# A change to a kernel

A Trainium2 kernel in Tile. Each change is traced through the code before it is run; then its result is given, and at the end why.

## The inputs

From the reference program:

~~~python
D_MODEL = 1024
BATCH = 1
SEQ = 1024
DEPTH = 1
MEM_LEN = 256
D_S5 = D_MODEL
S5_CH_PER_GROUP = 16
S5_GROUPS = D_S5 // S5_CH_PER_GROUP
S5_STATE = 64
D_M2 = 2 * D_MODEL
M2_HEADDIM = 64
M2_HEADS = D_M2 // M2_HEADDIM
M2_GROUPS = 4
M2_STATE = 128
M2_CONV = 4
M2_CHUNK = 128
D_XBC = D_M2 + 2 * M2_GROUPS * M2_STATE
XA_HEADS = 4
XA_HEADDIM = 128
D_XA = XA_HEADS * XA_HEADDIM
N_BRANCH = 3
D_FF = 2816
FFN_CONV = 3
D_IN = D_S5 + D_M2 + D_XBC + M2_HEADS + D_XA + N_BRANCH * D_MODEL
EPS = 1e-6
kernel_name = "hybrid_s5_ssd_xattn_gated_merge_convffn"
~~~

The reference program's inputs, by name, type and shape:

~~~text
x: float32 [1, 1024, 1024]
mem: float32 [1, 256, 1024]
norm_mix: float32 [1, 1024]
w_in: float32 [1, 1024, 9760]
s5_lambda_re: float32 [1, 64, 64]
s5_lambda_im: float32 [1, 64, 64]
s5_log_dt: float32 [1, 64]
s5_b_re: float32 [1, 64, 64, 16]
s5_b_im: float32 [1, 64, 64, 16]
s5_c_re: float32 [1, 64, 16, 64]
s5_c_im: float32 [1, 64, 16, 64]
s5_d: float32 [1, 1024]
w_a_val: float32 [1, 1024, 1024]
w_a_gate: float32 [1, 1024, 1024]
m2_conv_w: float32 [1, 4, 3072]
m2_conv_b: float32 [1, 3072]
m2_dt_bias: float32 [1, 32]
m2_a_log: float32 [1, 32]
m2_d: float32 [1, 32]
m2_norm: float32 [1, 2048]
w_b: float32 [1, 2048, 1024]
norm_mem: float32 [1, 1024]
w_kv: float32 [1, 1024, 1024]
w_c: float32 [1, 512, 1024]
w_out: float32 [1, 1024, 1024]
norm_ffn: float32 [1, 1024]
w_up: float32 [1, 1024, 5632]
ffn_conv_w: float32 [1, 3, 5632]
ffn_conv_b: float32 [1, 5632]
w_down: float32 [1, 2816, 1024]
norm_final: float32 [1024]
~~~

## The kernel

This version passes the check below. Parts that the changes do not touch are left out, as marked.

~~~python
from collections import deque
from contextlib import ExitStack
import concourse.bass as bass
import concourse.tile as tile
from concourse import mybir
from concourse._compat import with_exitstack
F32 = mybir.dt.float32
F32R = mybir.dt.float32r
I32 = mybir.dt.int32
AF = mybir.ActivationFunctionType
ALU = mybir.AluOpType
AX = mybir.AxisListType
PSUM = bass.MemoryType.PSUM
DRAM = bass.MemoryType.DRAM
P = 128
T = 1024
D = 1024
HALF = 512
KD = D // P
MEM = 256
EPS = 1e-6
DFF = 2816
NFF = DFF // P
C_U, C_Z, C_X, C_DT, C_Q, C_G = 0, 1024, 3072, 6144, 6176, 6688
NCH = 8
GELU_C = 0.7978845608028654
LOG2E = 1.4426950408889634
MAGIC = 12582912.0
class InOrder:
    def __init__(self, tc, engine):
        self.tc, self.engine, self.on, self.prev = tc, engine, False, None
    def _put(self, r):
        if self.on and self.prev is not None:
            self.tc.add_manual_dep(r.ins, self.prev.name,
                                   mybir.DependencyInfo(mybir.DependencyClass.NoSync, mybir.DependencyReason.SCHED_ONLY),
                                   reason="order")
        self.prev = r.ins
    def __getattr__(self, name):
        f = getattr(self.engine, name)
        def put(*args, **kw):
            r = f(*args, **kw)
            self._put(r)
            return r
        return put
@with_exitstack
def hybrid_layer(ctx: ExitStack, tc: tile.TileContext, a: dict, out: bass.AP, dbg: dict):
    nc = tc.nc
    V, S, G, TE, SY = (InOrder(tc, e) for e in (nc.vector, nc.scalar, nc.gpsimd, nc.tensor, nc.sync))
    ctx.enter_context(nc.allow_non_contiguous_dma(reason="small parameter layouts"))
    x = a["x"][0]
    w_in = a["w_in"][0]
    def pool(name, bufs=1, side="left", space=None):
        kw = {} if space is None else {"space": space}
        if space is None:
            kw["reuse_waits"] = "tile"
            kw["side"] = side
        return tc.tile_pool(name=name, bufs=bufs, **kw)
    cp = ctx.enter_context(pool("const"))
    wp = ctx.enter_context(pool("weights"))
    ep = ctx.enter_context(pool("epi"))
    banks = ExitStack()
    ctx.callback(lambda: banks.close())
    def set_banks(name, n_g, n_s):
        nonlocal banks, pg, ps
        banks.close()
        banks = ExitStack()
        pg = banks.enter_context(pool("pg" + name, bufs=2, space=PSUM)) if n_g else None
        ps = banks.enter_context(pool("ps" + name, bufs=n_s, space=PSUM))
    pg = ps = None
    set_banks("0", 2, 4)
    dp = ctx.enter_context(pool("dram", space=DRAM))
    def dram(name, shape):
        return dp.tile(shape, F32, name=name)
    ident = cp.tile([P, P], F32, name="ident")
    tri = cp.tile([P, P], F32, name="tri")
    ones = cp.tile([P, P], F32, name="ones")
    G.memset(ones, 1.0)
    G.affine_select(out=ident, in_=ones, pattern=[[1, P]], compare_op=ALU.is_equal,
                    fill=0.0, base=0, channel_multiplier=-1)
    G.affine_select(out=tri, in_=ones, pattern=[[1, P]], compare_op=ALU.is_ge,
                    fill=0.0, base=0, channel_multiplier=-1)
    def tt(o, i0, i1, op, e=V):
        e.tensor_tensor(out=o, in0=i0, in1=i1, op=op)
    def ts(o, i0, s1, op0, s2=None, op1=None, e=V):
        if s2 is None:
            e.tensor_scalar(out=o, in0=i0, scalar1=s1, scalar2=None, op0=op0)
        else:
            e.tensor_scalar(out=o, in0=i0, scalar1=s1, scalar2=s2, op0=op0, op1=op1)
    def stt(o, i0, s, i1, op0, op1):
        V.scalar_tensor_tensor(out=o, in0=i0, scalar=s, in1=i1, op0=op0, op1=op1)
    def copy(o, i, scale=1.0):
        S.activation(out=o, in_=i, func=AF.Copy, scale=scale)
    def split_into(h, l, src, scale=None, e=V):
        copy(h, src, 1.0 if scale is None else scale)
        if scale is None:
            tt(l, src, h.bitcast(F32), ALU.subtract, e)
        else:
            stt(l, src, scale, h.bitcast(F32), ALU.mult, ALU.subtract)
    def bc(ap, n):
        return ap.unsqueeze(len(ap.shape)).to_broadcast(list(ap.shape) + [n])
    def rsqrt(dst, ss, n, scale, tp):
        v = tp.tile([P, n], F32, tag="rs_v", name="rs_v", bufs=2)
        w = tp.tile([P, n], F32, tag="rs_w", name="rs_w", bufs=2)
        yi = tp.tile([P, n], I32, tag="rs_i", name="rs_i", bufs=2)
# ... lines 105 to 127 left out
    RING, RAWS = 6, 3
    RATE_S5, RATE_ATT, RATE_SSD = 1.0, 2.0, 1.75
    SSD_LAG = (7, 1)
    S5_LAG = (2, 1.5, 2, 0.5, 2, 3.5)
    U_PLAIN, FF_PLAIN = 4, 3
    G_S5, G_ATT, G_SSD = range(0, 9), range(9, 13), range(13, 24)
    def win(c0, m=P):
        return ("p", "w_in", 0, KD, c0, m)
# ... lines 136 to 155 left out
    PRODS = {"P1": ("A11", "B11"), "P2": ("A12", "B21"), "P6": ("S2", "T2"), "P5": ("S1", "T1"),
             "P7": ("S3", "T3"), "P3": ("S4", "B22"), "P4": ("A22", "T4")}
    CUT, NK = [0, 4, 8, 11], NFF // 2
    NC = len(CUT) - 1
    D_POOL = {"S1", "S2", "S3", "S4"}
# ... lines 161 to 174 left out
    def w_raw():
# ... lines 176 to 186 left out
        t = wp.tile(shape, F32, tag="wr", name="wr", bufs=RAWS)
        SY.dma_start(out=t, in_=a[nm][0][r0:r0 + nk * P, c0:c0 + m].rearrange("(k p) c -> p k c", p=P))
        rawt[n, r] = t
    def raw(n, r):
        while (n, r) not in rawt:
            w_raw()
        return rawt[n, r]
    def w_ent():
# ... lines 195 to 197 left out
        if jb[0] == "w":
            if e == "A12":
                r1, r2 = raw(n, 0), raw(n, 1)
                sm = {k: wns[0].tile([P, 4, P], F32, tag="wS", name="wS", bufs=5) for k in ("S1", "S2", "S3", "S4")}
# ... lines 202 to 218 left out
        h = wp.tile(shape, F32R, tag="wh", name="wh", bufs=RING)
        l = wp.tile(shape, F32R, tag="wl", name="wl", bufs=RING)
        split_into(h, l, src, e=G if jobs[n] in on_pool else V)
        ready.append((n, e, h, l))
    def take(job, e, live=0):
        n, e_ = ents[pos["use"]]
        assert jobs[n] == job and e_ == e, (jobs[n], e_, job, e)
        while pos["ent"] < min(pos["use"] - live + RING, len(ents)):
            if jobs[ents[pos["ent"]][0]][0] == "w" and not wns:
                break
            w_ent()
        while pos["raw"] < min(pos["freed"] + RAWS, len(raw_list)):
            w_raw()
        pos["use"] += 1
        _, _, h, l = ready.pop(0)
        return h, l
# ... lines 235 to 238 left out
    def step():
        while side:
            try:
                n = next(side[0])
                return 1.0 if n is None else n
            except StopIteration:
                side.popleft()
        return 1.0
    def finish():
        while side:
            step()
    def delay(n, fn):
        late.append([n, fn])
    def tick():
        run = []
        for d in late:
            d[0] -= 1
        while late and late[0][0] <= 0:
            run.append(late.pop(0)[1])
        for fn in run:
            fn()
        pace["credit"] = min(pace["credit"] + pace["rate"], pace["rate"] + 0.5)
        while pace["credit"] > 0 and side:
            pace["credit"] -= step()
    def flush():
        while late:
            late.pop(0)[1]()
    def mm3(o, pairs, first=True, last=True, again=False):
        n = len(pairs)
        for i, (ah, al, bh, bl) in enumerate(pairs):
            TE.matmul(o, ah, bh, start=first and i == 0, stop=False, skip_group_check=again)
            TE.matmul(o, ah, bl, start=False, stop=False, skip_group_check=again)
            TE.matmul(o, al, bh, start=False, stop=last and i == n - 1, skip_group_check=again)
    def gemm_fm(job, mv, by_rows=False):
        nk, m = job[3], job[5]
        ne = nk // 4
        es = [take(job, e, live=e) for e in range(ne)]
        o = pg.tile([P, T], F32, tag="g", name="g")
        for n in range(2 * ne):
            hf, e = (n % 2, n // 2) if by_rows else (n // ne, n % ne)
            h, l = es[e]
            mm3(o[0:m, hf * HALF:(hf + 1) * HALF], [(h[:, k, :], l[:, k, :]) + mv(4 * e + k, hf) for k in range(4)],
                first=e == 0, last=e == ne - 1)
            tick()
        return o
    def gemm_first(js, mv):
        es = [[take(jb, e, live=2 * n + e) for e in range(2)] for n, jb in enumerate(js)]
        os_ = []
        for n in range(len(js)):
            os_.append(pg.tile([P, T], F32, tag="g", name="g") if n < 2 else
                       [ps.tile([P, HALF], F32, tag="s", name="g3") for hf in range(2)])
        for hf in range(2):
            for o, ws in zip(os_, es):
                for e, (h, l) in enumerate(ws):
                    mm3(o[hf] if isinstance(o, list) else o[:, hf * HALF:(hf + 1) * HALF],
                        [(h[:, k, :], l[:, k, :]) + mv(4 * e + k, hf) for k in range(4)], first=e == 0, last=e == 1)
                    tick()
        return os_
    def gemm_halves(job, mv, epi):
        nk, m = job[3], job[5]
        es = [take(job, e, live=e) for e in range(nk // 4)]
        for hf in range(2):
            o = pg.tile([P, HALF], F32, tag="gh", name="gh")
            for e, (h, l) in enumerate(es):
                mm3(o[0:m], [(h[:, k, :], l[:, k, :]) + mv(4 * e + k, hf) for k in range(4)],
                    first=e == 0, last=e == len(es) - 1)
                tick()
            epi(slice(hf * HALF, (hf + 1) * HALF), o[0:m])
    def wino_run(pairs, ops, epi, last=None):
        def prod(o, job, e, op, first):
            h, l = take(job, e)
            bh, bl = ops[op]
            mm3(o, [(h[:, k, :], l[:, k, :], bh[:, k, :], bl[:, k, :]) for k in range(4)], first=first, again=not first)
            tick()
        def sc():
            return wns[0].tile([P, HALF], F32, tag="sc", name="sc", bufs=3)
        lo, hi = slice(0, HALF), slice(HALF, T)
        TE.on = True
        for n, jb in enumerate(("w", p) for p in pairs):
            A, B, C, E = (ps.tile([P, HALF], F32, tag="s", name="w" + k) for k in "ABCE")
            s1, s2 = sc(), sc()
            keep = last is not None and n == len(pairs) - 1
            ua, ub = ((ep if keep else wns[0]).tile([P, T], F32, tag="ev" if keep else "uu", name=u, bufs=4)
                      for u in ("ua", "ub"))
            prod(A, jb, "A11", "B11", True)
            copy(s1, A)
            prod(B, jb, "A12", "B21", True)
            tt(ua[:, lo], s1, B, ALU.add)
            prod(C, jb, "S1", "T1", True)
            copy(ub[:, hi], C)
            prod(A, jb, "S2", "T2", False)
            copy(s2, A)
            prod(E, jb, "A22", "T4", True)
            copy(ub[:, lo], E)
            prod(C, jb, "S4", "B22", False)
            tt(ua[:, hi], s2, C, ALU.add)
            prod(A, jb, "S3", "T3", False)
            tt(ub[:, hi], ub[:, hi], A, ALU.add)
            tt(ub[:, lo], ub[:, lo], A, ALU.add)
            if keep:
                last.append((n, ua, ub))
            else:
                epi(n, ua, ub)
        TE.on = False
    def wino_prep(b0, b1, t12, t3, t4, tmp, spill=None):
        for k in range(4):
            e1, e2, e3 = tmp(), tmp(), tmp()
            b11, b12, b21, b22 = e1[:, 0:HALF], e1[:, HALF:T], e2[:, 0:HALF], e2[:, HALF:T]
            t1, t2 = e3[:, 0:HALF], e3[:, HALF:T]
            for o, (h, l), kk in ((b11, b0, k), (b12, b1, k), (b21, b0, 4 + k), (b22, b1, 4 + k)):
                tt(o, h[:, kk, :].bitcast(F32), l[:, kk, :].bitcast(F32), ALU.add, G if kk < 4 else V)
            if spill is not None:
                SY.dma_start(out=spill[k], in_=b12)
            tt(t1, b12, b11, ALU.subtract)
# ... lines 353 to 359 left out
    def wino_ops(b0, b1, t12, t3):
        def part(t, i):
            return tuple(x[:, 4 * i:4 * i + 4, :] for x in t)
        return {"B11": part(b0, 0), "B21": part(b0, 1), "T4": part(b1, 0), "B22": part(b1, 1),
                "T1": part(t12, 0), "T2": part(t12, 1), "T3": t3}
    def open_wn(es, side="left"):
        wns.append(es.enter_context(pool("wn", side=side)))
        es.callback(wns.clear)
    def stash4():
        t = [ep.tile([P, T], F32, tag="ev", name="t4", bufs=4) for _ in range(2)]
        return [t[k // 2][:, k % 2 * HALF:(k % 2 + 1) * HALF] for k in range(4)]
    def uu_tmp():
        return wns[0].tile([P, T], F32, tag="uu", name="uut", bufs=4)
    def gain_row(v, gp):
        t = gp if isinstance(gp, bass.AP) else gp.tile([P, D], F32, tag="gain", name="gain")
        SY.dma_start(out=t, in_=v.partition_broadcast(P))
        return t
    def norm_x(xt, gain, hp_, bufs):
        ss = cp.tile([P, 1], F32, tag="nss", name="nss", bufs=2)
        rs = cp.tile([P, 1], F32, tag="nrs", name="nrs", bufs=2)
        hx = hp_.tile([P, D], F32, tag="ev", name="hx", bufs=bufs)
        S.activation(out=hx, in_=xt, func=AF.Square, accum_out=ss)
        rsqrt(rs, ss, 1, 1.0 / D, cp)
        if gain is None:
            ts(hx, xt, rs, ALU.mult)
        else:
            stt(hx, xt, rs, gain, ALU.mult, ALU.mult)
        return hx
    def norm_T(hx, dh, dl):
        for kq in range(2):
            pt = ps.tile([P, 4, P], F32, tag="s", name="pt")
            for k in range(4):
                TE.transpose(pt[:, k, :], hx[:, (kq * 4 + k) * P:(kq * 4 + k + 1) * P], ident)
            split_into(dh[:, kq * 4:kq * 4 + 4, :], dl[:, kq * 4:kq * 4 + 4, :], pt)
    def hl_tile(pl, shape, bufs, tag="hl"):
        h = pl.tile(shape, F32R, tag=tag + "H", name=tag + "H", bufs=bufs)
        l = pl.tile(shape, F32R, tag=tag + "L", name=tag + "L", bufs=bufs)
        return h, l
    stage_a = ExitStack()
    hp = stage_a.enter_context(pool("hT", side="right"))
    hB = [hl_tile(hp, [P, KD, HALF], 2) for _ in range(2)]
    s5e = ExitStack()
    s5p = s5e.enter_context(pool("s5p"))
    a1 = ExitStack()
    open_wn(a1)
    htp = a1.enter_context(pool("hTw", side="right"))
    t12 = hl_tile(htp, [P, KD, HALF], 1, "t12")
    t3 = hl_tile(htp, [P, 4, HALF], 1, "t3")
    gmix = wns[0].tile([P, D], F32, tag="gm", name="gmix")
    xts = [(ep if i < 4 else wns[0]).tile([P, D], F32, tag="ev" if i < 4 else "uu", name="xt", bufs=4) for i in range(8)]
# ... lines 410 to 415 left out
    sqd = pg.tile([P, T], F32, tag="g", name="sqd")
    dgs = wns[0].tile([P, 4, P], F32, tag="sc", name="dgs", bufs=3)
    def x_sq(i, ss, c):
        S.activation(out=sqd, in_=xts[i], func=AF.Square, accum_out=ss[:, c:c + 1])
    def x_rs(n):
        return (cp.tile([P, n], F32, tag="nss" + t, name="nss" + t, bufs=2) for t in "01")
    def x_T(i):
        hf, ii = divmod(i, 4)
        o = slice(ii * P, ii * P + P)
        for kq in range(2):
            pt = ps.tile([P, 4, P], F32, tag="s", name="pt")
            for k in range(4):
                xk = xts[i][:, (kq * 4 + k) * P:(kq * 4 + k + 1) * P]
                if hf == 0:
                    TE.matmul(pt[:, k, :], xk, dgs[:, ii, :], start=True, stop=True)
                else:
                    TE.transpose(pt[:, k, :], xk, ident)
            split_into(hB[hf][0][:, kq * 4:kq * 4 + 4, o], hB[hf][1][:, kq * 4:kq * 4 + 4, o], pt)
    for e in (V, S, G, TE):
        e.on = True
    for b in range(2):
        ss, rs = x_rs(2)
# ... lines 438 to 448 left out
    for e in (V, S, G, TE):
        e.on = False
    ss, rs = x_rs(4)
    for i in range(4):
# ... lines 453 to 457 left out
    def mv_h(k, hf):
        return hB[hf][0][:, k, :], hB[hf][1][:, k, :]
    def columns(name, rows):
        n = sum(r.shape[0] for r in rows)
        st = ep.tile([P, P], F32, tag="ev", name="colst", bufs=4)
        o = 0
        for r in rows:
            SY.dma_start(out=st[o:o + r.shape[0], :], in_=r)
            o += r.shape[0]
        pt = ps.tile([P, P], F32, tag="s", name="colps")
        TE.transpose(pt[:, 0:n], st[0:n, :], ident[0:n, 0:n])
        t = cp.tile([P, n], F32, name=name)
        V.tensor_copy(t, pt[:, 0:n])
        return t
    def chan(v):
        return v.rearrange("(m p) -> m p", p=P)
    colsA = columns("colsA", [chan(a["m2_conv_w"][0][j]) for j in range(4)] + [chan(a["m2_conv_b"][0])])
    halfA = cp.tile([P, 120], F32, name="halfA")
# ... lines 476 to 494 left out
    def cmul(o_r, o_i, ar_, ai_, br_, bi_, t1, t2, e=V):
        tt(t1, ar_, br_, ALU.mult, e)
        tt(t2, ai_, bi_, ALU.mult, e)
        tt(o_r, t1, t2, ALU.subtract, e)
        tt(t1, ar_, bi_, ALU.mult, e)
        tt(t2, ai_, br_, ALU.mult, e)
        tt(o_i, t1, t2, ALU.add, e)
    NP = 32
    keep = s5p.tile([P, 9 + 14, NP], F32, name="s5keep")
    fr, fi, ar, ai, a2r, a2i, a4r, a4i, r8 = (keep[:, i, :] for i in range(9))
    er, ei = keep[:, 9:16, :], keep[:, 16:23, :]
    dk = s5p.tile([32, NP], F32, name="s5dk")
    def s5_params():
        st0 = ep.tile([NP, 3 * P + 34], F32, tag="ev", name="s5stg", bufs=4)
# ... lines 509 to 517 left out
        pt = ps.tile([P, 4, 32], F32, tag="s", name="s5pt")
# ... lines 519 to 522 left out
        scr = ep.tile([P, 30, NP], F32, tag="ev", name="s5scr", bufs=4)
        it = iter(range(30))
        def small():
            return scr[:, next(it), :]
# ... lines 527 to 571 left out
        def unit(c_, s_):
            tt(t1, c_, c_, ALU.mult)
            tt(t2, s_, s_, ALU.mult)
            tt(t1, t1, t2, ALU.add)
            ts(t1, t1, -0.5, ALU.mult, 1.5, ALU.add)
            tt(c_, c_, t1, ALU.mult)
            tt(s_, s_, t1, ALU.mult)
# ... lines 579 to 615 left out
    def s5_work():
        with ExitStack() as es:
            sp = es.enter_context(pool("s5"))
            Tz = sp.tile([P, 16, NCH, 16], F32, name="s5T")
            G.memset(Tz, 0.0)
            bd = sp.tile([P, 2, NCH, 2, 16], F32, name="s5bd")
            G.memset(bd, 0.0)
            Hr = sp.tile([P, 8, P], F32, name="s5Hr")
            Hi = sp.tile([P, 8, P], F32, name="s5Hi")
# ... lines 625 to 628 left out
            def wt():
                return sp.tile([P, 4, P], F32, tag="w", name="s5w", bufs=5)
            def wv(n):
                return wt().rearrange("p j c -> p (j c)")[:, 0:8 * n].rearrange("p (j c) -> p j c", j=8)
            def fl(t, s0, n):
                return t.rearrange("p j s k -> p j (s k)")[:, :, s0 * 16:(s0 + n) * 16]
            def loads(q):
                jj = slice(8 * q, 8 * q + 8)
                braw = sp.tile([P, 2, 8, 16], F32, tag="braw", name="s5b")
                craw = ep.tile([P, 2, 2, 64], F32, tag="ev", name="s5c", bufs=4)
# ... lines 639 to 644 left out
                U = sp.tile([P, 16, P], F32, tag="U", name="s5U", bufs=2)
# ... lines 646 to 648 left out
            def powmul(tr, ti, jj, d0, s0, n, pr_, pi_):
                m = n * 16
                cmul(fl(tr, d0, n), fl(ti, d0, n), bc(pr_[:, jj], m), bc(pi_[:, jj], m),
                     fl(tr, s0, n), fl(ti, s0, n), wv(m), wv(m))
            def b_maps(jj, braw):
                BAr = sp.tile([P, 8, 8, 16], F32, tag="BAr", name="s5BAr")
                BAi = sp.tile([P, 8, 8, 16], F32, tag="BAi", name="s5BAi")
# ... lines 656 to 666 left out
            def c_transpose(craw):
                cps = ps.tile([P, 2, 8, 16], F32, tag="s", name="s5cps")
                for ri in range(2):
                    TE.transpose(cps[:, ri].rearrange("p j k -> p (j k)"),
                                 craw[:, ri].rearrange("p g c -> p (g c)"), ident)
                return cps
            def c_maps(jj, cps):
                CAr = sp.tile([P, 8, 9, 16], F32, tag="CAr", name="s5CAr")
                CAi = sp.tile([P, 8, 9, 16], F32, tag="CAi", name="s5CAi")
                V.tensor_copy(CAr[:, :, 0, :], cps[:, 0])
                V.tensor_copy(CAi[:, :, 0, :], cps[:, 1])
                powmul(CAr, CAi, jj, 1, 0, 1, ar, ai)
                powmul(CAr, CAi, jj, 2, 0, 2, a2r, a2i)
                powmul(CAr, CAi, jj, 4, 0, 4, a4r, a4i)
                powmul(CAr, CAi, jj, 8, 4, 1, a4r, a4i)
                return CAr, CAi
            def b_transpose(BA):
                BT = []
                for src, nm in zip(BA, ("BTr", "BTi")):
                    dst = sp.tile([P, 8, P], F32, tag=nm, name="s5" + nm)
                    for hh in range(2):
                        bps = ps.tile([P, 4, P], F32, tag="s", name="s5bps")
                        for j in range(4):
                            TE.transpose(bps[:, j, :], fl(src, 0, 8)[:, hh * 4 + j, :], ident)
                        copy(dst[:, hh * 4:hh * 4 + 4, :], bps)
                    BT.append(dst)
                return BT
            def lag_maps(q, CA):
                ksq = kS[q % 2]
                for hh in range(2):
                    kps = ps.tile([32, 4, P], F32, tag="s", name="s5kps")
# ... lines 698 to 702 left out
                    KT = wt()[0:32]
                    copy(KT, kps)
                    dg = sp.tile([32, 4, 16], F32, tag="dg", name="s5dg")
# ... lines 706 to 713 left out
            def phases(jj):
                Rr = sp.tile([P, 8, P], F32, tag="Rr", name="s5Rr")
                Ri = sp.tile([P, 8, P], F32, tag="Ri", name="s5Ri")
                G.memset(Rr[:, :, 0:1], 1.0)
                G.memset(Ri[:, :, 0:1], 0.0)
                return Rr, Ri
            def double(R, jj, ks):
                Rr, Ri = R
                tmp = ep.tile([P, 2, 8, 64], F32, tag="ev", name="s5ph", bufs=4)
                for k in ks:
                    n = 1 << k
                    cmul(Rr[:, :, n:2 * n], Ri[:, :, n:2 * n], bc(er[:, k, jj], n), bc(ei[:, k, jj], n),
                         Rr[:, :, 0:n], Ri[:, :, 0:n], tmp[:, 0, :, 0:n], tmp[:, 1, :, 0:n], G)
            def sums(hh, BT, U):
                s_ = []
                for nm, bt in zip(("s5sr", "s5si"), BT):
                    o = ps.tile([P, 4, P], F32, tag="s", name=nm)
                    for j in range(4):
                        jx = hh * 4 + j
                        for g2 in range(2):
                            pp = slice(g2 * 64, (g2 + 1) * 64)
                            TE.matmul(o[pp, j, :], bt[:, jx, pp], U[:, 2 * jx + g2, :], start=True, stop=True)
                    s_.append(o)
                return s_
# ... lines 738 to 753 left out
            def back(hh, R, W):
                hs = slice(hh * 4, hh * 4 + 4)
                (Rr, Ri), (Wr, Wi) = R, W
                n = P - 1
                c1, c2, c3, c4 = (wt()[:, :, 0:n] for _ in range(4))
                tt(c1, Wr[:, hs, 0:n], Rr[:, hs, 0:n], ALU.mult)
                tt(c2, Wi[:, hs, 0:n], Ri[:, hs, 0:n], ALU.mult)
                tt(Hr[:, hs, 1:P], c1, c2, ALU.subtract)
                tt(c3, Wr[:, hs, 0:n], Ri[:, hs, 0:n], ALU.mult)
                stt(c4, Wi[:, hs, 0:n], -1.0, Rr[:, hs, 0:n], ALU.mult, ALU.mult)
                tt(Hi[:, hs, 1:P], c4, c3, ALU.subtract)
            def outputs(hh, U, CA):
                yps = [ps.tile([P, 4, P], F32, tag="s", name="s5yp") for _ in range(2)]
                for j in range(4):
                    jx = hh * 4 + j
                    for g2 in range(2):
                        g = 2 * jx + g2
                        TE.matmul(yps[g2][:, j, :], Tz[:, g].rearrange("p t k -> p (t k)"), U[:, g, :],
                                  start=True, stop=False)
                    for cm, hm, last in ((CA[0], Hr, False), (CA[1], Hi, True)):
                        for g2 in range(2):
                            pp = slice(g2 * 64, (g2 + 1) * 64)
                            TE.matmul(yps[g2][:, j, :], fl(cm, 1, 8)[pp, jx, :], hm[pp, jx, :],
                                      start=False, stop=last)
                return yps
            def gelu(q, hh, yps):
                Y = sp.tile([P, 4, 2, P], F32, tag="Y", name="s5Y")
                for g2, yp in enumerate(yps):
                    e1 = Y[:, :, g2, :]
                    S.activation(out=e1, in_=yp, func=AF.Square)
                    ts(e1, e1, 0.044715, ALU.mult, 1.0, ALU.add)
                    tt(e1, e1, yp, ALU.mult)
                    S.activation(out=e1, in_=e1, func=AF.Tanh, scale=GELU_C)
                    stt(e1, e1, 1.0, yp, ALU.add, ALU.mult)
                return Y
            def y_store(q, hh, Y):
                gb = 16 * q + 8 * hh
                for t in range(8):
                    SY.dma_start(out=yv[:, gb:gb + 8, t, :],
                                 in_=Y[t * 16:(t + 1) * 16].rearrange("p j g c -> p (j g) c"))
            old = None
            nl = loads(0)
            yield
            for q in range(5):
# ... lines 798 to 801 left out
                if q < 4:
                    U, braw, craw = nl
                    BA = b_maps(jj, braw)
                    R = phases(jj)
# ... lines 806 to 814 left out
                if q < 4:
                    BT = b_transpose(BA)
                    double(R, jj, [6])
                    CA = c_maps(jj, cps)
# ... lines 819 to 834 left out
                W = [sp.tile([P, 8, P], F32, tag=t_, name="s5W") for t_ in ("BAr", "BAi")]
# ... lines 836 to 841 left out
    id16 = cp.tile([32, 16], F32, name="id16")
    tt(id16, ident[0:32, 0:16], ident[0:32, 16:32], ALU.add)
    def u_out(m, *os_):
        ut = ep.tile([P, NCH, P], F32, tag="ev", name="ut", bufs=4)
        n = P // len(os_)
        for i, o in enumerate(os_):
            copy(ut[:, :, i * n:(i + 1) * n], o.rearrange("p (c s) -> p s c", s=8))
        S.dma_start(out=uS[m * P:(m + 1) * P], in_=ut)
    def xc_store(m, t):
        g, sl = divmod(m, 4) if m < 16 else (m - 16, 4) if m < 20 else (m - 20, 5)
        if m >= 24:
            g, sl = (m - 24) // 4, 6 + m % 4
        SY.dma_start(out=xcS[g, :, :, sl, :].rearrange("c p t -> p c t"),
                     in_=t.rearrange("p (c t) -> p c t", t=P))
    def x_out(m, o):
        v = ep.tile([P, T], F32, tag="ev", name="xv", bufs=4)
        t = ep.tile([P, T], F32, tag="ev", name="xt", bufs=4)
        S.activation(out=v, in_=o, func=AF.Identity, scale=halfA[:, 72 + m:73 + m], bias=halfA[:, 96 + m:97 + m])
        for s in (1, 2, 3):
            c = (3 - s) * 24 + m
            stt(v[:, s:T], o[:, 0:T - s], halfA[:, c:c + 1], v[:, s:T], ALU.mult, ALU.add)
        S.activation(out=t, in_=v, func=AF.Tanh)
        stt(v, t, 1.0, v, ALU.add, ALU.mult)
        xc_store(m, v)
    def z_out(m, o):
        z = ep.tile([P, T], F32, tag="ev", name="zs", bufs=4)
        S.activation(out=z, in_=o, func=AF.Tanh, scale=0.5)
        stt(z, z, 1.0, o, ALU.add, ALU.mult)
        xc_store(24 + m, z)
# ... lines 871 to 882 left out
    def a1_epi(n, ua, ub):
        for (t, m), u in zip(a1_outs[n], (ua, ub)):
            out_fn[t](m, u)
    def mem_work():
        hxs = []
        for i in range(2):
            xt = ep.tile([P, D], F32, tag="ev", name="mt", bufs=4)
            SY.dma_start(out=xt, in_=a["mem"][0][i * P:(i + 1) * P, :])
            hxs.append(norm_x(xt, None, ep, 4))
        yield
        for kq in range(2):
            mt = ep.tile([P, 4, MEM], F32, tag="ev", name="memT", bufs=4)
            for k2 in range(2):
                pt = ps.tile([P, 2, MEM], F32, tag="s", name="pt")
# ... lines 897 to 903 left out
            SY.dma_start(out=memS[:, kq * 4:kq * 4 + 4, :], in_=mt)
        yield
    side.extend([s5_params(), mem_work()])
    pace.update(rate=0.2, credit=0.0)
    set_banks("1", 0, 8)
    a1_last = []
    wino_run(a1_pairs, wino_ops(hB[0], hB[1], t12, t3), a1_epi, a1_last)
    finish()
    for k in range(4):
        b12 = wns[0].tile([P, HALF], F32, tag="wS", name="b12", bufs=5)
        SY.dma_start(out=b12, in_=hbS[k])
        split_into(hB[1][0][:, k, :], hB[1][1][:, k, :], b12)
    a1.close()
    def gate_tile(m):
        t = ep.tile([P, T], F32, tag="ev", name="gt", bufs=4)
        gemm_halves(win(C_G + m * P), mv_h, lambda s, o: S.activation(out=t[:, s], in_=o, func=AF.Tanh, scale=0.5))
        SY.dma_start(out=gS[m // 8, m % 8], in_=t)
    set_banks("2", 1, 6)
    TE.on = SY.on = S.on = True
    s5 = s5_work()
    next(s5)
    a1_epi(*a1_last[0])
    side.append(s5)
    pace.update(rate=RATE_S5, credit=0.0)
    for m in range(4):
        t = ep.tile([P, T], F32, tag="ev", name="qt", bufs=4)
        gemm_halves(win(C_Q + m * P), mv_h, lambda s, o: copy(t[:, s], o))
        SY.dma_start(out=qS[m], in_=t)
    for m in G_S5:
        if m == G_S5[-1]:
            finish()
        gate_tile(m)
    s5e.close()
    S.on = False
    pace["rate"] = 0.0
    def att_work(tp, qT):
        w_kv = a["w_kv"][0]
        scale = 128 ** -0.5
        mh = tp.tile([P, KD, MEM], F32R, name="memH")
        ml = tp.tile([P, KD, MEM], F32R, name="memL")
        for k in range(0, KD, 4):
            r = ep.tile([P, 4, MEM], F32, tag="ev", name="mr", bufs=4)
            SY.dma_start(out=r, in_=memS[:, k:k + 4, :])
            split_into(mh[:, k:k + 4, :], ml[:, k:k + 4, :], r)
        for m in range(4):
            SY.dma_start(out=qT[:, m, :], in_=qS[m])
        yield
        kT = tp.tile([P, 4, MEM], F32, name="kT")
        v = tp.tile([P, 2, 4, P], F32, name="vtok")
        vTs = []
        def v_tok(m, vT):
            vp = ps.tile([P, 2, P], F32, tag="s", name="vps")
            for kt in range(2):
                TE.transpose(vp[:, kt, :], vT[:, kt * P:(kt + 1) * P], ident)
            V.tensor_copy(v[:, :, m, :], vp)
        for m in range(8):
            o = ps.tile([P, MEM], F32, tag="s", name="kvps")
            ws = [take(("p", "w_kv", 0, KD, m * P, P), e, live=e) for e in range(2)]
            mm3(o, [(ws[k // 4][0][:, k % 4, :], ws[k // 4][1][:, k % 4, :], mh[:, k, :], ml[:, k, :])
                    for k in range(KD)])
            if m < 4:
                copy(kT[:, m, :], o)
            else:
                vT = tp.tile([P, MEM], F32, tag="vT", name="vT", bufs=2)
# ... lines 968 to 973 left out
        def scores(h, u):
            sc = ps.tile([P, 2, MEM], F32, tag="s", name="sc")
            mx = tp.tile([P, 2], F32, tag="mx", name="mx", bufs=3)
            sm = tp.tile([P, 2], F32, tag="sm", name="sm", bufs=3)
            pr = tp.tile([P, 2, MEM], F32, tag="pr", name="pr", bufs=4)
# ... lines 979 to 990 left out
        def probs_T(pr, pT, i2):
            tp_ = ps.tile([P, 2, 2, P], F32, tag="s", name="ptps")
            for kt in range(2):
                for i in range(2):
                    TE.transpose(tp_[:, kt, i, :], pr[:, i, kt * P:(kt + 1) * P], ident)
            copy(pT[:, :, i2 * 2:i2 * 2 + 2, :], tp_)
        def values(h, hf, pT):
            o = ps.tile([P, HALF], F32, tag="s", name="pvps")
            for kt in range(2):
                TE.matmul(o, v[:, kt, h, :], pT[:, kt].rearrange("p i t -> p (i t)"),
                          start=kt == 0, stop=kt == 1)
            at = tp.tile([P, HALF], F32, tag="at", name="at", bufs=2)
            copy(at, o)
            SY.dma_start(out=atS[h * P:(h + 1) * P, hf * HALF:(hf + 1) * HALF], in_=at)
        units = [(h, u) for h in range(4) for u in range(4)]
        prs, pts = {}, {}
        for n in range(len(units) + 4):
            if n < len(units):
                prs[n] = scores(*units[n])
            if 0 <= n - 2 < len(units):
                h, u = units[n - 2]
                if u % 2 == 0:
                    pts[h, u // 2] = tp.tile([P, 2, 4, P], F32, tag="pT", name="pT", bufs=2)
# ... lines 1014 to 1018 left out
    ssd = ExitStack()
    ds0 = ssd.enter_context(pool("ssd0", side="right"))
    NC32 = [P, NCH, 32]
    acc = ds0.tile([P, T], F32, name="acc")
    G.memset(acc, 0.0)
    def bias_row(v, nm):
        t = ds0.tile([P, 32], F32, name=nm)
        SY.dma_start(out=t, in_=v.partition_broadcast(P))
        return t
    dtb = bias_row(a["m2_dt_bias"][0], "dtb")
    alog = bias_row(a["m2_a_log"][0], "alog")
    dcol = ds0.tile([P, 16], F32, name="dcol")
# ... lines 1031 to 1033 left out
    sdt = ds0.tile(NC32, F32, name="sdt")
    atok = ds0.tile(NC32, F32, name="atok")
    sds = ds0.tile(NC32, F32, name="sds")
    sdec = ds0.tile(NC32, F32, name="sdec")
    def bch(ap):
        return ap.unsqueeze(1).to_broadcast([P, NCH, 32])
    def dt_work(dT, q_):
        if True:
            na = q_.tile([P, 32], F32, name="na")
            ex = q_.tile([P, 5, 32], F32, name="ex")
            exp_small(na, alog, [ex[:, i, :] for i in range(5)])
            ts(na, na, -1.0, ALU.mult)
            dp_ = ps.tile(NC32, F32, tag="s", name="dtps")
            for c in range(NCH):
                TE.transpose(dp_[:, c, :], dT[:, c * P:(c + 1) * P], ident[0:32, 0:32])
            vv, e, z, z2, q = (q_.tile(NC32, F32, name=f"dt{i}") for i in range(5))
# ... lines 1050 to 1066 left out
            cu = ps.tile(NC32, F32, tag="s", name="cups")
            TE.matmul(cu, tri, dA, start=True, stop=True)
            V.tensor_copy(atok, cu)
            la = ps.tile(NC32, F32, tag="s", name="laps")
# ... lines 1071 to 1074 left out
            aTs = q_.tile([32, NCH, P], F32, name="aTs")
            for c4 in range(0, NCH, 4):
                aT = ps.tile([32, 4, P], F32, tag="s", name="aTps")
# ... lines 1078 to 1083 left out
    with ExitStack() as es:
        tp = es.enter_context(pool("att"))
        qT = tp.tile([P, 4, T], F32, name="qT")
        att = att_work(tp, qT)
        next(att)
        dT = tp.tile([32, T], F32, name="dtT")
# ... lines 1090 to 1096 left out
        for m in G_ATT[1:]:
            gate_tile(m)
            if m == G_ATT[1]:
                next(dtw, None)
        finish()
    def ssd_work():
        steps = [(g, c) for g in range(4) for c in range(NCH)]
        def loads(g, c):
            xc = dsp.tile([P, 10, P], F32, tag="xc", name="xc", bufs=5)
            SY.dma_start(out=xc, in_=xcS[g, c])
            seg = dsp.tile([P, 8, P], F32, tag="seg", name="seg", bufs=5)
            SY.dma_start(out=seg, in_=aD[c, 8 * g:8 * g + 8, :].partition_broadcast(P))
            ea = dsp.tile([P, 4, P], F32, tag="ea", name="ea", bufs=5)
            for h2 in range(2):
                SY.dma_start(out=ea[h2 * 64:(h2 + 1) * 64],
                             in_=eD[c].rearrange("(m h) t -> h m t", h=2)[h2, g * 4:g * 4 + 4].partition_broadcast(64))
            return xc, seg, ea
        def prep(g, c, xc, seg):
# ... lines 1115 to 1117 left out
            xp = ps.tile([P, 8, 64], F32, tag="s", name="xp")
            for j in range(4):
                TE.transpose(xp[:, 2 * j:2 * j + 2, :].rearrange("p h d -> p (h d)"), xs[j], ident)
            bp = ps.tile([P, 2, P], F32, tag="s", name="bp")
            TE.transpose(bp[:, 0, :], Bf, ident)
            TE.matmul(bp[:, 1, :], Bf, Cf, start=True, stop=True)
            xdt = dsp.tile([P, 8, 64], F32, tag="xdt", name="xdt", bufs=3)
            xdd = dsp.tile([P, 8, 64], F32, tag="xdd", name="xdd", bufs=3)
            Bt = dsp.tile([P, P], F32, tag="Bt", name="Bt", bufs=3)
            cbm = dsp.tile([P, P], F32, tag="cbm", name="cbm", bufs=2)
# ... lines 1128 to 1141 left out
        for n, (g, c) in enumerate(steps):
# ... lines 1143 to 1151 left out
            yd = ps.tile([P, 4, P], F32, tag="s", name="yd")
            if c > 0:
                yo = ps.tile([P, 4, P], F32, tag="s", name="yo")
# ... lines 1155 to 1160 left out
            if c < NCH - 1:
                st_ = ps.tile([P, 8, 64], F32, tag="s", name="st")
                TE.matmul(st_, Bt, xdd, start=True, stop=True)
                Hn = dsp.tile([P, 8, 64], F32, tag="Hs", name="Hs", bufs=2)
# ... lines 1165 to 1169 left out
            y = dsp.tile([P, 4, P], F32, tag="y", name="y", bufs=2)
# ... lines 1171 to 1177 left out
            sq = dsp.tile([P, 4, P], F32, tag="sq", name="sq")
# ... lines 1179 to 1185 left out
    def load_chunk(src, pl, bufs, scale=None, cols=None, perm=False):
        h, l = hl_tile(pl, [P, 4, T], bufs)
        for k in range(4):
            raw = ep.tile([P, T], F32, tag="ev", name="ck", bufs=4)
            SY.dma_start(out=raw, in_=src[k * P:(k + 1) * P])
            hv, lv, rv = h[:, k, :], l[:, k, :], raw[:, :]
            if perm:
                hv = hv.rearrange("p (c t) -> p c t", t=8)
                lv = lv.rearrange("p (c t) -> p c t", t=8)
                rv = rv.rearrange("p (t c) -> p c t", t=8)
            split_into(hv, lv, rv, scale if cols is None else cols[:, k:k + 1])
        return h, l
    ssd1 = ExitStack()
    dsp = ssd1.enter_context(pool("ssd"))
    side.append(ssd_work())
    pace["rate"] = RATE_SSD
    for m in G_SSD:
        if m == G_SSD[-1]:
            finish()
            ssd1.close()
            cps = ExitStack()
            cpl = cps.enter_context(pool("cp0"))
            ch = load_chunk(atS, cpl, 1)
        gate_tile(m)
    sst = ps.tile([P, 8], F32, tag="s", name="sst")
    for i in range(8):
        TE.matmul(sst[:, i:i + 1], acc[:, i * P:(i + 1) * P], ones[:, 0:1], start=True, stop=True)
    ssb = cp.tile([P, 8], F32, name="ssb")
# ... lines 1214 to 1216 left out
    set_banks("3", 2, 4)
    TE.on = SY.on = False
    h2s = ExitStack()
    h2p = h2s.enter_context(pool("h2", side="right"))
    mgs = ExitStack()
    mgp = mgs.enter_context(pool("mg", side="right"))
    wb = ExitStack()
    wbp = wb.enter_context(pool("wb"))
    mg = mgp.tile([P, KD, T], F32, tag="m32", name="mg")
    def mv_c(chunks):
        def f(k, hf):
            h, l = chunks[k // 4]
            return h[:, k % 4, hf * HALF:(hf + 1) * HALF], l[:, k % 4, hf * HALF:(hf + 1) * HALF]
        return f
    def gate_in(b, m):
        t = ep.tile([P, T], F32, tag="ev", name="gi", bufs=4)
        SY.dma_start(out=t, in_=gS[b, m])
        return t
    for m in range(KD):
        if m == 2:
            invb = wbp.tile([P, T], F32, name="invb")
            ivt = wbp.tile([P, 8], F32, name="ivt")
            rsqrt(ivt, ssb, 8, 1.0 / 2048, cp)
        if m == 4:
            for hf in range(2):
                ib = ps.tile([P, 4, P], F32, tag="s", name="ib")
                for i in range(4):
                    dgi = wbp.tile([P, P], F32, tag="dgi", name="dgi", bufs=4)
# ... lines 1245 to 1252 left out
    for m in range(KD):
        gt = gate_in(0, m)
        og = gemm_fm(("p", "w_a_gate", 0, KD, m * P, P), mv_c(cg), m == 0)
        sg = ep.tile([P, T], F32, tag="ev", name="sg", bufs=4)
        S.activation(out=sg, in_=og, func=AF.Tanh, scale=0.5)
# ... lines 1258 to 1277 left out
    wo = ExitStack()
    wop = wo.enter_context(pool("wo"))
    gffn = gain_row(a["norm_ffn"][0], wop)
    mhl.append(hl_tile(h2p, [P, KD, HALF], 2))
    for k in range(KD):
        split_into(mhl[1][0][:, k, :], mhl[1][1][:, k, :], mg[:, k, HALF:T], 0.5)
    x1 = mgp.tile([P, 8, D], F32, tag="m32", name="x1")
    for i in range(8):
        SY.dma_start(out=x1[:, i, :], in_=x[i * P:(i + 1) * P, :])
    sq4 = wop.tile([P, 8, 4], F32, name="sq4")
    h2 = [None, None]
    for nq in range(4):
        ws = [take(("o", nq, kk), e, live=2 * kk + e) for kk in range(2) for e in range(2)]
        for i in range(8):
# ... lines 1292 to 1294 left out
            o = ps.tile([P, 256], F32, tag="s", name="wops")
# ... lines 1296 to 1304 left out
            if nq == 3 and i % 2:
# ... lines 1306 to 1308 left out
                for n in range(2):
                    hx = ep.tile([P, D], F32, tag="ev", name="hx", bufs=4)
# ... lines 1311 to 1316 left out
    def mv_2(k, hf):
        h, l = h2[hf]
        return h[:, k, :], l[:, k, :]
    ff = ExitStack()
    t3p = ff.enter_context(pool("t3p", side="right"))
    open_wn(ff, "right")
    t12 = hl_tile(h2p, [P, KD, HALF], 2)
    t3 = hl_tile(t3p, [P, 4, HALF], 1, "t3")
    def ff_conv(m, o):
        v = ep.tile([P, T], F32, tag="ev", name="fv", bufs=4)
        S.activation(out=v, in_=o, func=AF.Identity, scale=colsB[:, m:m + 1], bias=colsB[:, 44 + m:45 + m])
        for s in (1, 2):
            c = (2 - s) * 44 + m
            stt(v[:, s:T], o[:, 0:T - s], colsC[:, c:c + 1], v[:, s:T], ALU.mult, ALU.add)
        return v
    def ff_a(j, oa):
        va = ff_conv(j, oa)
        S.activation(out=va, in_=va, func=AF.Silu)
        return va
    def ff_b(j, va, ob):
        vb = ff_conv(NFF + j, ob)
        tt(va, va, vb, ALU.mult)
        SY.dma_start(out=aS[j * P:(j + 1) * P, :], in_=va)
    def ff_epi(n, ua, ub):
        ff_b(FF_PLAIN + n, ff_a(FF_PLAIN + n, ua), ub)
# ... lines 1342 to 1344 left out
    for j in range(FF_PLAIN):
        js = [("p", "w_up", 0, KD, m * P, P) for m in (j, NFF + j)]
        if j == 0:
            pace["rate"] = 0.0
            os_ = gemm_first(js, mv_2)
            pace["rate"] = 0.6
            S.on = True
            va = ff_a(j, os_[0])
            ff_b(j, va, os_[1])
# ... lines 1354 to 1356 left out
    finish()
    S.on = False
    pace["rate"] = 0.0
    for k in range(4):
# ... lines 1361 to 1366 left out
    set_banks("5", 0, 4)
    dap = ctx.enter_context(pool("da"))
    dps = [ctx.enter_context(pool(nm, side="right")) for nm in ("dw1", "dw2", "da1", "da2")]
    dxp = ctx.enter_context(pool("dx", side="right"))
    xfp = ctx.enter_context(pool("xf", side="right"))
    lo, hi = slice(0, HALF), slice(HALF, T)
    blk, dready = {}, deque()
    dpos = {"ent": 0, "use": 0}
    def d_load(k, b, halves=False):
        kk = k + NK * b
        rw = dps[b].tile([P, T], F32, tag="r", name=f"rw{b}", bufs=4)
        ra = dps[2 + b].tile([P, T], F32, tag="r", name=f"ra{b}", bufs=4)
# ... lines 1379 to 1389 left out
    def d_prep():
# ... lines 1391 to 1394 left out
        for nm, pl, tg, bufs in ((an, dap, "a", RING), (wn_, wp, "w", RING)):
            h = pl.tile([P, HALF], F32R, tag=tg + "h", name=tg + "h", bufs=bufs)
            l = pl.tile([P, HALF], F32R, tag=tg + "l", name=tg + "l", bufs=bufs)
# ... lines 1398 to 1400 left out
        def new(s, nm):
            blk[nm, k] = dxp.tile([P, HALF], F32, tag=s, name=s, bufs=4)
            return blk[nm, k]
        def inplace(nm, old, i0, i1, e=V):
            o = blk[old, k]
            tt(o, blk[i0, k], blk[i1, k], ALU.subtract, e)
            blk[nm, k] = o
# ... lines 1408 to 1422 left out
    def d_take(live=0):
        while dpos["ent"] < min(dpos["use"] - live + RING, len(dents)):
            d_prep()
        dpos["use"] += 1
        return dready.popleft()
    SY.on = True
    first = [(d_load(k, 0, True), d_load(k, 1, True)) for k in range(CUT[1])]
    for parts in [f[0] for f in first] + [f[1] for f in first]:
        for t in parts:
            SY.dma_start(out=t[0][0], in_=t[0][1])
    for f in first:
        for t in f[0] + f[1]:
            SY.dma_start(out=t[1][0], in_=t[1][1])
    S.on, S.prev = True, None
    for _ in first:
        d_prep()
    ff_epi(*ff_last[0])
    S.on = False
    gfin = gain_row(a["norm_final"], xfp)
    x1 = [xfp.tile([P, D], F32, name=f"x1f{i}") for i in range(8)]
    sq2 = xfp.tile([P, 8, 2], F32, name="sq2")
    def half_done(i, s):
        sq = ep.tile([P, HALF], F32, tag="ev", name="sq", bufs=4)
        xc = x1[i][:, s]
        S.activation(out=sq, in_=xc, func=AF.Square, accum_out=sq2[:, i, s.start // HALF:s.start // HALF + 1])
        tt(xc, xc, gfin[:, s], ALU.mult, G)
    def final_norm(i, n):
        ss = cp.tile([P, n], F32, tag="nss", name="nss", bufs=2)
        rs = cp.tile([P, n], F32, tag="nrs", name="nrs", bufs=2)
        tt(ss, sq2[:, i:i + n, 0], sq2[:, i:i + n, 1], ALU.add)
        rsqrt(rs, ss, n, 1.0 / D, cp)
        for q in range(n):
            if q % 2:
                copy(x1[i + q], x1[i + q], rs[:, q:q + 1])
            else:
                ts(x1[i + q], x1[i + q], rs[:, q:q + 1], ALU.mult)
            SY.dma_start(out=out[(i + q) * P:(i + q + 1) * P, :], in_=x1[i + q])
    DST = {"P1": ((0, lo),), "P2": ((0, lo),), "P6": ((0, hi),), "P5": ((4, hi),),
           "P7": ((4, lo), (4, hi)), "P3": ((0, hi),), "P4": ((4, lo),)}
    FIRST = {("P1", 0), ("P6", 0), ("P5", 0), ("P7", 0)}
    acc4 = [None, None]
    TE.on = True
    for p, c in prods:
        n = CUT[c + 1] - CUT[c]
# ... lines 1467 to 1469 left out
        if not more:
            acc4[tg] = [ps.tile([P, HALF], F32, tag=f"s{tg}", name=f"d{p}") for _ in range(4)]
        bank = acc4[tg]
        def part(i, k, r):
            ah, al, bh, bl = r
            mm3(bank[i], [(ah[:, i * P:(i + 1) * P], al[:, i * P:(i + 1) * P], bh, bl)],
                first=k == 0 and not more, last=k == n - 1, again=more)
        def done(i):
            for q, (i0, s) in enumerate(DST[p]):
                xc = x1[i0 + i][:, s]
                if (p, c) in FIRST and q == 0:
                    copy(xc, bank[i])
                else:
                    tt(xc, xc, bank[i], ALU.add)
# ... lines 1484 to 1499 left out
        if c == 1 and p in ("P1", "P6", "P7", "P4"):
            for i in range(2):
                i += 2 * ("P1", "P6", "P7", "P4").index(p)
                xr = ep.tile([P, D], F32, tag="ev", name="x1r", bufs=4)
# ... lines 1504 to 1511 left out
_INS = ["x", "mem", "norm_mix", "w_in", "s5_lambda_re", "s5_lambda_im", "s5_log_dt", "s5_b_re", "s5_b_im",
# ... lines 1513 to 1515 left out
def kernel(**inputs):
    import numpy as _np
    import concourse.bacc as _bacc
    from concourse.bass_utils import run_bass_kernel_spmd as _run
    nc = _bacc.Bacc("TRN2", target_bir_lowering=False, num_devices=1)
    arrays, args = {}, {}
    for name in _INS:
        v = _np.ascontiguousarray(inputs[name])
        arrays[f"in_{name}"] = v
        args[name] = nc.dram_tensor(f"in_{name}", v.shape, mybir.dt.from_np(v.dtype), kind="ExternalInput").ap()
    out = nc.dram_tensor("out", (1, T, D), F32, kind="ExternalOutput").ap()
# ... lines 1527 to 1531 left out
~~~

## The check

Each version is built for the chip and then run in the instruction-level simulator with its race detector on. The run must end, and the outputs must be finite and agree with the reference within bounds. A version can fail by a data race, a semaphore race, a deadlock, NaN or inf, wrong values, a read of memory that it has not written, or a refusal by the build. The simulator fills memory that was never written with NaN and refuses most reads of bytes that still belong to an earlier tile. Tile gives a tile its slot at its first write; tiles of one tag take their slots in the order in which the code first writes them, while other ready work may be reordered; a deadlock over slots is found when the kernel is built.

## Change 1, to the kernel above

~~~diff
--- before.py
+++ after.py
@@ -61,12 +61,13 @@
     banks = ExitStack()
     ctx.callback(lambda: banks.close())
     def set_banks(name, n_g, n_s):
-        nonlocal banks, pg, ps
+        nonlocal banks, pg, ps, ps2
         banks.close()
         banks = ExitStack()
         pg = banks.enter_context(pool("pg" + name, bufs=2, space=PSUM)) if n_g else None
-        ps = banks.enter_context(pool("ps" + name, bufs=n_s, space=PSUM))
-    pg = ps = None
+        ps2 = None if n_g else [banks.enter_context(pool(f"p{n}" + name, bufs=n_s // 2, space=PSUM)) for n in range(2)]
+        ps = ps2[0] if ps2 else banks.enter_context(pool("ps" + name, bufs=n_s, space=PSUM))
+    pg = ps = ps2 = None
     set_banks("0", 2, 4)
     dp = ctx.enter_context(pool("dram", space=DRAM))
     def dram(name, shape):
@@ -315,7 +316,7 @@
         lo, hi = slice(0, HALF), slice(HALF, T)
         TE.on = True
         for n, jb in enumerate(("w", p) for p in pairs):
-            A, B, C, E = (ps.tile([P, HALF], F32, tag="s", name="w" + k) for k in "ABCE")
+            A, B, C, E = (ps2[(n + 1) % 2].tile([P, HALF], F32, tag="s", name="w" + k) for k in "ABCE")
             s1, s2 = sc(), sc()
             keep = last is not None and n == len(pairs) - 1
             ua, ub = ((ep if keep else wns[0]).tile([P, T], F32, tag="ev" if keep else "uu", name=u, bufs=4)
@@ -931,10 +932,10 @@
         SY.dma_start(out=qS[m], in_=t)
     for m in G_S5:
         if m == G_S5[-1]:
+            S.on = False
             finish()
         gate_tile(m)
     s5e.close()
-    S.on = False
     pace["rate"] = 0.0
     def att_work(tp, qT):
         w_kv = a["w_kv"][0]
~~~

### Trace

1. Hunks in order.
 - `set_banks`: for `n_g == 0` it now opens two PSUM pools, `p0…` and `p1…`, each with `bufs=n_s // 2`, and sets `ps = ps2[0]`. For nonzero `n_g` it opens the old `ps` pool and sets `ps2 = None`.
 - `ps2` is initialised beside `pg` and `ps`.
 - `wino_run`: A, B, C, E (tag "s", one 2 KiB bank each) come from `ps2[(n + 1) % 2]`.
 - `S.on = False` moves from after `s5e.close()` to before `finish()` at `G_S5[-1]`, m = 8. It touches ScalarE order edges only.

2. Printed calls.
 - ("0",2,4): `pg` tag "g" is [P,1024] F32, 4 KiB = 2 banks, × 2 = 4; `ps` adds 4; total 8 banks.
 - ("1",0,8): two pools of 4 = 8 banks.
 - ("2",1,6): tag "gh", 2 banks, plus 6 = 8.
 - ("3",2,4): 4 + 4 = 8.
 - ("5",0,4): two pools with `bufs=2`.
 The Trainium skill's PSUM page gives 8 banks per partition, so no total overflows.

3. Is `ps2` bound when `wino_run` uses it? For the first run, `set_banks("1", 0, 8)` stands just before, so both pools exist. Pair 0 uses `ps2[1]`, pair 1 `ps2[0]`, pair 2 `ps2[1]`. The call before the feed-forward run is in left-out lines, so its `n_g` is not known and no finding rests on it.

4. Can pair 1 starve in `ps2[0]`, which side work shares? `s5_params` and `mem_work` allocate `ps.tile(..., tag="s")` there. Pair 1 writes A, B, C, then E. If a side tile `pt` is written after C, the four slots hold A, B, C, pt. E then needs B or pt freed. B's last reader is `tt(ua[:, lo], s1, B, ALU.add)`, and its inputs are finished before E's product, so B frees without E. If `pt` comes between A and B, B's release still depends on nothing later than C. Even pairs meet no side tile. The printed lines show no cycle here; the generators' bodies are partly left out.

5. Does reuse of a bank across pairs race? Pair 2's A takes a `ps2[1]` slot from pair 0, and Tile waits for the release, which depends on all accessors (`tt(ub[:, lo], ub[:, lo], A, ALU.add)` for A). The start flag of that pair's first product clears only its own bank. Ordered.

6. Moved `S.on = False`: the remaining `s5_work` steps and `gate_tile(8)` lose NoSync edges on ScalarE. Those edges carried scheduling order, not semaphores; data dependencies of `gelu`, `b_transpose` and `u_out` tiles are still tracked by Tile. First writes within one tag keep code order. `_put` still updates `S.prev`, and the next `S.on = True` in the feed-forward links onto a real instruction. Part of `s5_work` is left out; what is printed gives no fault.

7. Last phase, `set_banks("5", 0, 4)`. Before the change `ps` had `bufs=4`, and tags "s0" and "s1" took 4 banks each, 8 in all. Now `ps = ps2[0]` has `bufs=2`, so each tag has two slots; `ps2[1]` gets no tile in the printed code. The allocation is `acc4[tg] = [ps.tile([P, HALF], F32, tag=f"s{tg}", ...) for _ in range(4)]`: four tiles on a two-slot tag.

8. Are the four needed at once? The loop around `part` and `done` is left out. If k is outer, with `CUT[1] - CUT[0] = 4`, TensorE writes bank[0], bank[1], then bank[2] at k = 0, while bank[0] still needs k = 1..3.

9. Could an i-outer order (all k, then `done(i)`) rescue it? `acc4` is kept across products: `if not more` makes new tiles, otherwise `bank = acc4[tg]`, with `first=k == 0 and not more` and `again=more`. `FIRST` has ("P6", 0) copied to (0, hi), and P7 goes to both lower halves. That matches `wino_run`, where A holds P1, then adds S2·T2, then S3·T3. So bank[0] of P1 is accessed again by P6 and P7, after P1's bank[2] was written in program order. The left-out assignment of `more` was not seen, but it has no other printed use.

10. Follow the slots for P1, c = 0: bank[0] takes slot 0 and bank[1] slot 1. bank[2]'s first matmul waits for a release. bank[0]'s release waits for its later matmuls and read. `TE.on = True` chains every matmul behind bank[2]'s, so those cannot be issued first. bank[1] is in the same position. The cycle is closed: bank[2] write → bank[0] release → later TensorE matmul → bank[2] write. It does not depend on timing.

11. Weighing: the wino pools and the ScalarE move raise nothing firm. The halved `bufs` of `ps` in phase "5" gives a certain slot cycle on either loop order, expected to be found when the kernel is built. The unseen feed-forward `set_banks` call is a lesser risk. The forecast is a deadlock.

Verdict before the run: it deadlocks (chance of passing: 3 in 100).

### Result

The version deadlocked.

~~~text
DeadlockException: Deadlock detected!
Tile dP1_17892 (needed by I-17932, InstMatmult from kernel.py::41) is waiting for a slot of tag 's0' of pool 'p05' (bufs=2); all of that tag's slots are held by dP1_17890, dP1_17891.
Tile ah_17938 (needed by I-17940, InstActivation from kernel.py::41) is waiting for a slot of tag 'ah' (without tag= or offset=, a tile's tag is its name) of pool 'da' (bufs=6); all of that tag's slots are held by ah_17836, ah_17844, ah_17852, ah_17860, ah_17894, ah_17910.
Tile wh_17942 (needed by I-17944, InstActivation from kernel.py::41) is waiting for a slot of tag 'wh' (without tag= or offset=, a tile's tag is its name) of pool 'weights' (bufs=6); all of that tag's slots are held by wh_17840, wh_17848, wh_17856, wh_17864, wh_17898, wh_17914.
Tile ra0_18183 (needed by I-18184, InstDMACopy from kernel.py::41) is waiting for a slot of tag 'r' of pool 'da1' (bufs=4); all of that tag's slots are held by ra0_17789, ra0_17793, ra0_17797, ra0_17801.
If the tiles on a line above must be live at the same time, raise bufs= for their tag or give some of them another tag.
  line 1528, in kernel: with tile.TileContext(nc) as tc:
~~~

## Trying a fix

Steps 7 and 10 already found this. The message's tag 's0' of pool 'p05' (bufs=2) is the halved `n_s` of `set_banks("5", 0, 4)`; dP1_17890 and dP1_17891 are bank[0] and bank[1], and dP1_17892 is bank[2], the third of four.

~~~diff
--- before.py
+++ after.py
@@ -1366,5 +1366,5 @@
     h2s.close()
     cps.close()
-    set_banks("5", 0, 4)
+    set_banks("5", 0, 8)
     dap = ctx.enter_context(pool("da"))
     dps = [ctx.enter_context(pool(nm, side="right")) for nm in ("dw1", "dw2", "da1", "da2")]
@@ -1470,5 +1470,5 @@
         tg = (prods.index((p, c))) % 2
         if not more:
-            acc4[tg] = [ps.tile([P, HALF], F32, tag=f"s{tg}", name=f"d{p}") for _ in range(4)]
+            acc4[tg] = [ps2[tg].tile([P, HALF], F32, tag=f"s{tg}", name=f"d{p}") for _ in range(4)]
         bank = acc4[tg]
         def part(i, k, r):
~~~

Each of the two pools now has `bufs=4` and serves one tag, so four accumulators fit in each and the total is 8 banks, as before the change. The waits on 'ah', 'wh' and 'ra0' should clear once the matmuls advance. The remaining risk is a fault hidden until now: the alternating wino pools, a left-out user of `ps` in the last phase, or the earlier `S.on = False`. None looks likely, so a pass is expected. Chance of passing: 88 in 100.

The patched version passed the check.

The run confirms the cure: with four slots behind each accumulator tag the build completes and the check passes; the patched version was not run on a chip. No part of the change is given up, since `wino_run` still alternates its pools and `S.on = False` stays moved. The two edits were run together, so neither is proven alone. Among the printed calls with `n_g` of 0, the only other one already passes 8.

## Why change 1 failed

A tile waits for a slot of its own tag in its own pool, and a slot is released only when every access of the tile that holds it is over. The message states the first half, and the cycle of step 10 follows from the second. Before the change, the pool `ps` of the last phase had `bufs=n_s`, so each of its tags had four slots for the four banks that `acc4[tg]` makes.

On a chip. The build stops while the instructions are being ordered, so no program exists and nothing reaches a chip.

The trace in hindsight. Steps 7 and 10 decided it: four tiles on a two-slot tag, then a cycle through the TensorE order edges. Steps 8 and 9 rest on left-out lines, the loop around `part` and the value of `more`. The message does not print the loop order, but the outcome agrees with either reading. The doubt in step 3 is likely settled: the failing build traced past the feed-forward part to phase "5", and the patched version passes with that call untouched. The wino pools of steps 4 and 5 and the ScalarE move of step 6 stand unchanged in the patched version, which passed the check.

To carry over. When a shared pool helper starts to split its `bufs` over several pools, list every call of the helper and compare, per tag, the slots of the pool that the code really uses with the tiles that must be live at once. Here the call for a later phase lost half its slots although the split was meant for `wino_run`.
